# A change to a kernel

A Trainium2 kernel in Tile. Each change is traced through the code before it is run; then its result is given, and at the end why.

## The inputs

From the reference program:

~~~python
D_MODEL = 1024
BATCH = 1
SEQ = 512
DEPTH = 2
N_MIXERS = 2
N_HGRN_LAYERS = (DEPTH + 1) // 2
N_ATTN_LAYERS = DEPTH // 2
HGRN_EXPAND = 128
HGRN_HEADS = D_MODEL // HGRN_EXPAND
HGRN_KEY_DIM = HGRN_EXPAND
HGRN_VAL_DIM = D_MODEL // HGRN_HEADS
HGRN_QK_WIDTH = HGRN_HEADS * HGRN_KEY_DIM
HGRN_V_WIDTH = HGRN_HEADS * HGRN_VAL_DIM
HGRN_IN_WIDTH = 2 * HGRN_QK_WIDTH + 2 * HGRN_V_WIDTH
HGRN_CHUNK = 64
ATTN_HEAD_DIM = 128
DILATED_GROUPS = ((128, 1), (512, 4), (2048, 16))
HEADS_PER_GROUP = 4
N_GROUPS = len(DILATED_GROUPS)
ATTN_HEADS = HEADS_PER_GROUP * N_GROUPS
ATTN_WIDTH = ATTN_HEADS * ATTN_HEAD_DIM
ROPE_THETA = 10000.0
D_FF = ((8 * D_MODEL // 3 + 255) // 256) * 256
NORM_EPS = 1e-6
DEPTH_2 = 1
NSA_HEADS = 8
NSA_KV_GROUPS = 2
NSA_HPG = NSA_HEADS // NSA_KV_GROUPS
NSA_HEAD_DIM = 64
N_NSA_BRANCH = 3
CMP_LEN = 32
CMP_STRIDE = 16
CMP_HIDDEN = 128
SLC_LEN = 64
SLC_TOPK = 16
WINDOW = 512
Q_BLOCK = 128
FORCE_SCORE = 1.0e4
GLA_HEADS = 4
GLA_DK = 64
def setup_inputs(seed=0):
    out = dict(first_inputs(seed))
    for name, value in second_inputs(seed + 1).items():
        if name != "x":
            out[name + "_2"] = value
    return out
def setup_inputs(seed=0):
    import zlib
    import numpy as np
    out = dict(_drawn_inputs(seed))
    spreads = {}
    factors = {'hgrn_out_norm': 3.049,
     'norm_mix_2': 3.783,
     'cmp_pe_k_2': 8.0,
     'cmp_pe_v_2': 22.821,
     'gla_gate_b_2': 3.461,
     'gla_norm_2': 7.57,
     'norm_ffn_2': 12.243}
    for name, (base, spread) in spreads.items():
        noise = np.random.default_rng([zlib.crc32(name.encode()), seed]).standard_normal(out[name].shape)
        drawn = base * np.exp(spread * noise) if base else spread * noise
        out[name] = jnp.asarray(drawn.astype(out[name].dtype))
    for name, factor in factors.items():
        out[name] = (out[name] * factor).astype(out[name].dtype)
    return out
~~~

## The kernel

This version passes the check below. Parts that the changes do not touch are left out, as marked.

~~~python
from collections import deque
import numpy as np
import concourse.bass as bass
import concourse.tile as tile
from concourse import mybir
F32 = mybir.dt.float32
F32R = mybir.dt.float32r
U8 = mybir.dt.uint8
AF = mybir.ActivationFunctionType
ALU = mybir.AluOpType
AX = mybir.AxisListType
S = 512
D = 1024
KD = 8
# ... lines 15 to 18 left out
UNIT = 1024
# ... lines 20 to 39 left out
def weight_plan():
    plan = []
    def fm(name, ks, tiles, lead=1):
        out = []
        groups = [tiles[:lead]] + [[t] for t in tiles[lead:]]
        for grp in groups:
            for k in ks:
                for t in grp:
                    out.append((name, k, t))
        return out
    def cols(o, n=128):
        return np.arange(o, o + n)
    def ffn(name_in, name_down, name_up=None):
        out = []
        for half in range(2):
# ... lines 55 to 62 left out
    for p in range(4):
# ... lines 64 to 77 stand in the diff
    o_kv = 512
# ... lines 79 to 86 left out
    tiles = [cols(o_kv), cols(o_kv + 128)]
# ... lines 88 to 90 left out
    for half in range(2):
        c += [("win2", k, tok[half * 404:half * 404 + 404]) for k in range(KD)]
    qrows = nsa_rows()
    tiles = [cols(o_kv + 256), cols(o_kv + 512)]
    tiles += [qrows[j * 128:j * 128 + 128] for j in range(4)]
# ... lines 96 to 104 stand in the diff
    return plan
def plan_units(chunks):
# ... lines 107 to 114 left out
    if cur:
# ... lines 116 to 122 stand in the diff
        self.sp_p = ctx.enter_context(tc.tile_pool(name="w_split", bufs=self.SPLIT))
# ... lines 124 to 131 left out
        self.raw, self.split = {}, {}
        self.at, self.pos, self.idx = 0, 0, 0
# ... lines 134 to 151 left out
            raw = self.raw_p.tile([128, UNIT], F32, name="w_raw", tag="w_raw")
# ... lines 153 to 155 left out
    def take(self, n):
        ap, widths, w = self.units[self.at]
        if self.idx == 0:
            self.split.pop(self.at - 1, None)
            self.ahead(self.at)
        assert widths[self.idx] == n, (self.at, self.idx, widths, n)
        hi, lo = self.split[self.at]
        r = hi[:, self.pos:self.pos + n], lo[:, self.pos:self.pos + n]
        self.idx += 1
        self.pos += n
        if self.idx == len(widths):
            self.at, self.idx, self.pos = self.at + 1, 0, 0
        return r
class Program:
    def __init__(self, tc, ctx, I, O, dbg=None):
        self.tc, self.nc, self.I, self.O = tc, tc.nc, I, O
        self.dbg_aps = dbg or {}
        nc = self.nc
# ... lines 174 to 193 stand in the diff
        return self.acc_p.tile([128, 512], F32, name="acc", tag="acc")
    def mx(self, shape=(128, 512)):
        return self.mx_p.tile(list(shape), F32, name="mx", tag="mx")
    def ms(self, shape=(128, 512)):
        return self.ms_p.tile(list(shape), F32, name="ms", tag="ms")
# ... lines 199 to 220 stand in the diff
            self.hooks.popleft()()
        if not self.hooks:
            for e in self.evq:
                e()
            self.evq = []
    def mm3(self, out, a, b, first, last):
# ... lines 227 to 247 stand in the diff
        self.n_acc = [None, None]
    def norm_feed(self, k, fast=False):
# ... lines 250 to 256 stand in the diff
        scales = [1.0] if self.n_pre is None else [1.0, self.n_pre[:, k:k + 1]]
        for i, sc in enumerate(scales):
            if self.n_acc[i] is None:
                self.n_acc[i] = self.s2("sq_acc")
                self.a.activation(self.n_acc[i], x, AF.Square, scale=sc)
            else:
                sq = self.s2("sq")
                self.a.activation(sq, x, AF.Square, scale=sc)
                e = self.v if k == KD - 1 else self.g
                e.tensor_add(self.n_acc[i], self.n_acc[i], sq)
    def norm_stats(self):
        ps = self.ms()
# ... lines 269 to 285 left out
    def rsqrt_small(self, src):
        rt, r = self.sm("rt"), self.sm("r")
        self.a.activation(rt, src, AF.Sqrt, scale=1.0 / D, bias=self.eps)
        self.v.reciprocal(r, rt)
        return r
# ... lines 291 to 297 stand in the diff
        self.v.tensor_copy(self.r_bc, self.bcast(self.r_tok))
        if self.after_norm:
# ... lines 300 to 316 stand in the diff
        nc.gpsimd.dma_start(self.cst, I["consts"])
        self.ones = self.const.tile([128, 128], F32, name="ones")
        nc.vector.memset(self.ones, 1.0)
        self.eps = self.const.tile([128, 1], F32, name="eps")
        nc.vector.memset(self.eps, EPS)
        c = {n: self.cst[:, a:b] for n, (a, b) in CC.items()}
        self.c = c
        self.ident = c["ident"]
        self.lvl = self.const.tile([128, 384], U8, name="lvl")
        self.win_mask = self.cst[:, CC["causal"][0] + 384:CC["prev"][1]]
        self.V = {n: self.vec[:, a:b] for n, (a, b) in VC.items()}
    def decay(self, Q, K, T, Vj, gain, done):
# ... lines 329 to 335 stand in the diff
        ps = [self.mx((128, 2, 2, 128)) for _ in range(2)]
        for c in range(4):
# ... lines 338 to 350 stand in the diff
            Tv = T.rearrange("p a (n two) -> p a n two", two=2)
# ... lines 352 to 366 left out
            else:
                dst = Sd.rearrange("p a c (n two h) -> p (a c) n two h", two=2, h=h)[:, :, :, 1, :]
                mk = self.lvl[:, None, 64 * li:64 * li + 64].to_broadcast([128, 8, 64]).rearrange("p a (n h) -> p a n h", h=h)
                v.copy_predicated(dst, mk, ps.rearrange("p a c (n h) -> p (a c) n h", h=h))
# ... lines 371 to 377 stand in the diff
                self.mm(ps[:, es, b], K[:, i, 256 * b:256 * b + 128], Q[:, es, 256 * b + 128:256 * b + 256])
# ... lines 379 to 416 stand in the diff
        lg = self.V["lb"].rearrange("p (r k) -> p r k", r=3)
        mxl, ex = self.sm("lb_m", (128, 8)), self.const.tile([128, 3, 8], F32, name="lb_e")
# ... lines 419 to 425 left out
        v.reciprocal(lb, lb)
# ... lines 427 to 433 stand in the diff
            a.activation(sg, t, AF.Sigmoid)
            return t, sg
        for p in range(4):
            Q, K, F = self.s4("Q"), self.s4("K"), self.s4("F")
            V = self.s4("V", (128, 4, 256))
            banks = [self.acc_p.tile([128, 2, 256], F32, name="accv", tag="acc") for _ in range(2)]
            for k in range(KD):
                w = self.W.take(256)
                for b in range(4):
                    uh, ul = (t[:, 128 * b:128 * b + 128] for t in self.u[k])
                    out = banks[b // 2][:, b % 2]
# ... lines 445 to 451 stand in the diff
                    a.activation(V[:, b], banks[b // 2][:, b % 2], AF.Copy, scale=self.r_tok[:, b:b + 1])
            def evac_qf(i, ps, Q=Q, K=K, F=F, p=p):
                e, h = i % 2, 2 * p + i % 2
                t, sg = swish(ps, "qf")
                if i < 2:
                    g.tensor_mul(Q[:, e], t, sg)
                else:
                    v.tensor_scalar(F[:, e], sg, om[:, h:h + 1], lb[:, h:h + 1], op0=ALU.mult, op1=ALU.add)
                    v.tensor_scalar(K[:, e], F[:, e], -1.0, 1.0, op0=ALU.mult, op1=ALU.add)
# ... lines 461 to 491 stand in the diff
        self.nc.gpsimd.dma_start(cosr, self.I["rope"][0])
        self.nc.gpsimd.dma_start(sinr, self.I["rope"][1])
        perm = [self.s2("perm", (128, 4, 128)) for _ in range(2)]
# ... lines 495 to 502 stand in the diff
        def scores(gi, q, k, st):
            w = 256 if gi == 0 else 128
            nb = 2 if gi == 0 else 1
            P = self.s4("P", (128, 4, w)) if gi == 0 else self.s2("P", (128, 4, w))
# ... lines 507 to 523 left out
            v.tensor_scalar(nm, m, -scale, None, op0=ALU.mult)
            for b in range(4):
# ... lines 526 to 541 stand in the diff
            for gi in range(3):
                P, nm, l = st[gi]
                dst = lse0 if gi == 0 else L[:, gi]
                a.activation(dst, l, AF.Ln)
# ... lines 546 to 552 stand in the diff
            v.tensor_copy(L[:, 0], ps[:, 0:4])
            mxl, sl = self.sm("mxl"), self.sm("sl")
# ... lines 555 to 563 left out
            for gi in range(3):
                v.reciprocal(rl[gi], st[gi][2])
# ... lines 566 to 572 stand in the diff
            Y, c0 = self.sm("Y", (128, 4, 4)), self.sm("c0")
            v.tensor_mul(Y, ps[:, 0:16].rearrange("p (b r) -> p b r", r=4), self.c["rsel"][:, None, :].to_broadcast([128, 4, 4]))
            v.tensor_reduce(c0, Y, axis=AX.X, op=ALU.add)
            v.tensor_mul(rl[0], rl[0], c0)
# ... lines 577 to 606 stand in the diff
                gi, w = divmod(i, 3)
# ... lines 608 to 614 stand in the diff
                v.tensor_mul(t2[0:64], ps[64:128], sinr[64:128])
                v.tensor_mul(t2[64:128], ps[0:64], sinr[0:64])
# ... lines 617 to 634 stand in the diff
        ident = self.ident
        g1 = self.V["final"]
        def residual():
            ps = self.bcast(self.r1_tok)
# ... lines 639 to 645 stand in the diff
        swap = self.s2("swap", (128, 512))
# ... lines 647 to 667 stand in the diff
            sg, hid = self.s2("sg", (128, 2, 31)), self.s2("hid", (128, 2, 32))
# ... lines 669 to 675 stand in the diff
                for e in range(2):
                    v.tensor_copy(kc[64 * e:64 * e + 64, e], ps[64 * e:64 * e + 64, e])
            else:
                ps = self.mx((64, 64))
# ... lines 680 to 686 stand in the diff
            g.memset(GQ[j][0:64, 1], 0.0)
            g.memset(GQ[j][64:128, 0], 0.0)
        def evac_1(i, ps):
            r = self.r_bc
            if i < 2:
                st = self.s4("st", (128, 2, 512))
                n = 496
                v.tensor_mul(st[0:64, 0, 0:n], ps[0:64, 0:n], r[0:64, 0:n])
# ... lines 695 to 701 stand in the diff
                for e in range(2):
                    sl = slice(64 * e, 64 * e + 64)
# ... lines 704 to 710 stand in the diff
            for k in range(KD):
                w = self.W.take(404)
                for b in range(4):
                    uh, ul = (z[:, 128 * b:128 * b + 128] for z in self.u[k])
                    out = banks[b][:, 0:404]
# ... lines 716 to 723 stand in the diff
                if half == 0:
                    a.activation(VS[:, b], banks[b][:, 0:256], AF.Copy, scale=r)
                    a.activation(GL[:, b], banks[b][:, 256:296], AF.Copy, scale=r)
# ... lines 727 to 742 stand in the diff
                z, e = self.s2("z"), self.s2("e")
                v.tensor_scalar(z, ps, self.V["gb"][:, j:j + 1], None, op0=ALU.add)
                v.scalar_tensor_tensor(e, z, -1.0, z, op0=ALU.mult, op1=ALU.max)
                a.activation(e, e, AF.Exp, scale=-1.0)
                a.activation(e, e, AF.Ln, bias=self.ones[:, 0:1])
# ... lines 748 to 782 stand in the diff
            q = qraw[j]
            ps = self.mx((128, 4, 2, 32))
            for i in range(4):
                self.mm(ps[:, i], q[:, 128 * i:128 * i + 128], kc)
            P = self.s2("Pc", (128, 4, 2, 32))
            m, l = self.sm("cm", (128, 4, 2)), self.sm("cl", (128, 4, 2))
            cadd, cmul = (self.c[n].rearrange("p (i n) -> p i n", n=32)[:, :, None, :].to_broadcast([128, 4, 2, 32]) for n in ("cadd", "cmul"))
            v.tensor_add(P, ps, cadd)
            v.tensor_reduce(m, P, axis=AX.X, op=ALU.max)
            v.tensor_sub(P, P, m[:, :, :, None].to_broadcast([128, 4, 2, 32]))
            a.activation(P, P, AF.Exp)
            v.tensor_reduce(l, P, axis=AX.X, op=ALU.add)
            v.reciprocal(l, l)
# ... lines 796 to 818 stand in the diff
                ps = self.mx()
                p = self.s2("P")
# ... lines 821 to 827 stand in the diff
# ... lines 828 to 836 left out
        def pt_stage(P):
            blocks = [(3, kb) for kb in range(4)] + [(2, kb) for kb in range(3)] + [(1, 0), (1, 1), (0, 0)]
            out = {}
            for n, b0 in enumerate((0, 4, 8)):
# ... lines 841 to 847 stand in the diff
        def pv_stage(j, e, br, PT, w):
# ... lines 849 to 854 left out
            dst = oa[j][:, :, 64 * e:64 * e + 64]
            g.tensor_add(dst, dst, tmp)
# ... lines 857 to 863 stand in the diff
            sc, pt = {}, {}
# ... lines 865 to 931 stand in the diff
        for half in range(2):
            hh = [None] * FH
            sr = {}
            def evac_up(i, ps):
                if i % 2 == 0:
                    gs, sg = self.s2("gs"), self.s2("sg")
                    v.tensor_mul(gs, ps, self.r_bc)
                    a.activation(sg, gs, AF.Silu)
                    g.tensor_mul(sg, sg, self.r_bc)
                    sr[i // 2] = sg
                else:
                    h = self.s2("h")
                    v.tensor_mul(h, ps, sr.pop(i // 2))
                    hh[i // 2] = self.split(h, "h")
# ... lines 946 to 957 left out
        gn = self.V["final2"]
# ... lines 959 to 962 left out
    def run(self, ctx, stop=None):
        self.setup()
        self.W = Weights(self.tc, ctx, self.I)
# ... lines 966 to 982 left out
        self.ffn(None, pre=self.V["final"], gain=g12)
# ... lines 984 to 1066 left out
        small.append(np.concatenate([f[n][0], f[n][0]], axis=1))
# ... lines 1068 to 1080 left out
    I = {n[3:]: nc.dram_tensor(n, a.shape, mybir.dt.from_np(a.dtype), kind="ExternalInput").ap() for n, a in arrays.items()}
# ... lines 1082 to 1087 left out
~~~

## The check

Each version is built for the chip and then run in the instruction-level simulator with its race detector on. The run must end, and the outputs must be finite and agree with the reference within bounds. A version can fail by a data race, a semaphore race, a deadlock, NaN or inf, wrong values, a read of memory that it has not written, or a refusal by the build. The simulator fills memory that was never written with NaN and refuses most reads of bytes that still belong to an earlier tile. Tile gives a tile its slot at its first write; tiles of one tag take their slots in the order in which the code first writes them, while other ready work may be reordered; a deadlock over slots is found when the kernel is built. The race detector takes semaphore waits and drains, with what follows from them, as order. Queue order serves between TensorE's matmuls and transposes, except in the row-tile case below; on another engine it does not order a compute instruction's write after an earlier compute instruction's read, whatever the distance. It also counts as data races, when nothing orders them, two engines on one PSUM bank and 32-partition quadrant, reads included; two matmuls from different row tiles of one tiling mode into one bank and quadrant; and two Pool instructions in which different Q7 cores both read or both write the same 16 partitions, the cores being counted from each operand's start partition. A wait on an engine's compute instruction covers its earlier compute instructions. Most reads of SBUF or PSUM bytes last written under another tensor's name are refused, padding included.

## Change 1, to the kernel above

~~~diff
--- before.py
+++ after.py
@@ -64,14 +64,14 @@
         c += [("hin", k, cols(2048 + p * 256, 256)) for k in range(KD)]
         c += fm("hin", range(KD), [cols(p * 256), cols(p * 256 + 128), cols(1024 + p * 256), cols(1024 + p * 256 + 128)])
     c += fm("hin", range(KD), [cols(3072 + h * 128) for h in range(8)])
-    c += fm("hout", range(KD), [cols(m * 128) for m in range(8)], 2)
+    c += fm("hout", range(KD), [cols(m * 128) for m in range(8)], 4)
     plan.append(("hgrn", c))
     plan.append(("ffn0", ffn("fin0", "fdn0")))
     c = []
     for t in range(4):
         tiles = [cols(w * 1536 + (g * 4 + t) * 128) for g in range(3) for w in range(3)]
         c += fm("qkv", range(KD), tiles, 2 if t == 0 else 1)
-    c += fm("aout", [4 * g + t for t in range(4) for g in range(3)], [cols(m * 128) for m in range(8)], 2)
+    c += fm("aout", [4 * g + t for t in range(4) for g in (1, 2, 0)], [cols(m * 128) for m in range(8)], 4)
     plan.append(("attn", c))
     plan.append(("ffn1", ffn("fin1", "fdn1")))
     c = []
@@ -96,9 +96,9 @@
     tiles += [cols(o_rg + h * 128) for h in range(4)]
     tiles += [cols(o_mg + i * 1024 + m * 128) for m in range(8) for i in range(2)]
     c += fm("win2", range(KD), tiles)
-    for m in range(8):
-        c += fm("upn", range(4), [cols(m * 128)])
-        c += fm("upg", range(4), [cols(m * 128)])
+    for m in range(0, 8, 2):
+        c += fm("upg", range(4), [cols(m * 128), cols(m * 128 + 128)], 2)
+        c += fm("upn", range(4), [cols(m * 128), cols(m * 128 + 128)], 2 if m == 0 else 1)
     c += fm("wout2", range(KD), [cols(m * 128) for m in range(8)], 2)
     plan.append(("blk2", c))
     plan.append(("ffn2", ffn("fin2", "fdn2")))
@@ -116,7 +116,7 @@
         units.append((cur, w))
     return units
 class Weights:
-    RAW, SPLIT = 4, 3
+    RAW, SPLIT = 3, 3
     def __init__(self, tc, ctx, aps):
         self.nc = tc.nc
         self.raw_p = ctx.enter_context(tc.tile_pool(name="w_raw", bufs=self.RAW))
@@ -174,20 +174,22 @@
         self.v, self.a, self.g, self.t = nc.vector, nc.scalar, nc.gpsimd, nc.tensor
         PS = bass.MemoryType.PSUM
         self.const = ctx.enter_context(tc.tile_pool(name="const", bufs=1))
-        self.p2 = ctx.enter_context(tc.tile_pool(name="p2", bufs=54))
-        self.p4 = ctx.enter_context(tc.tile_pool(name="p4", bufs=11))
+        self.p2 = ctx.enter_context(tc.tile_pool(name="p2", bufs=27))
+        self.p4 = ctx.enter_context(tc.tile_pool(name="p4", bufs=26))
         self.small = ctx.enter_context(tc.tile_pool(name="small", bufs=24))
         self.acc_p = ctx.enter_context(tc.tile_pool(name="acc", bufs=4, space=PS))
         self.mx_p = ctx.enter_context(tc.tile_pool(name="mx", bufs=3, space=PS))
         self.ms_p = ctx.enter_context(tc.tile_pool(name="ms", bufs=1, space=PS))
-        self.bg, self.hooks, self.evq = deque(), deque(), []
-        self.blocks = 0
+        self.bg, self.hooks, self.evq = [], deque(), []
+        self.now = 0.0
         self.after_norm = None
-        self.every = 4
     def s2(self, name, shape=(128, 512), dt=F32):
         return self.p2.tile(list(shape), dt, name=name, tag="s2")
     def s4(self, name, shape=(128, 2, 512), dt=F32):
         return self.p4.tile(list(shape), dt, name=name, tag="s4")
+    def pair(self, name):
+        t = self.s4(name, dt=F32R)
+        return t[:, 0], t[:, 1]
     def sm(self, name, shape=(128, 4)):
         return self.small.tile(list(shape), F32, name=name, tag="sm")
     def acc(self):
@@ -199,22 +201,25 @@
     def dbg(self, name, ap):
         if name in self.dbg_aps:
             self.nc.gpsimd.dma_start(self.dbg_aps[name], ap)
-    def tick(self, n=1):
-        for _ in range(n):
-            while self.bg:
-                try:
-                    next(self.bg[0])
-                    break
-                except StopIteration:
-                    self.bg.popleft()
+    def spawn(self, gen, delay=0.0, first=False):
+        ent = [gen, self.now + delay]
+        self.bg.insert(0, ent) if first else self.bg.append(ent)
+    def step(self, ent):
+        self.now = max(self.now, ent[1])
+        try:
+            ent[1] = self.now
+            ent[1] = next(ent[0]) + self.now
+        except StopIteration:
+            self.bg.remove(ent)
+    def tick(self):
+        for ent in self.bg:
+            if ent[1] <= self.now:
+                return self.step(ent)
+    def force(self):
+        self.step(min(self.bg, key=lambda e: e[1]))
     def drain(self):
         while self.bg:
-            self.tick()
-    def count(self):
-        self.blocks += 1
-        if self.blocks >= self.every:
-            self.blocks = 0
-            self.tick()
+            self.force()
     def tile_end(self, evacs):
         self.evq += evacs
         if self.hooks:
@@ -227,21 +232,26 @@
         self.t.matmul(out, a[1], b[0], start=first, stop=False, skip_group_check=True)
         self.t.matmul(out, a[0], b[0], start=False, stop=False, skip_group_check=True)
         self.t.matmul(out, a[0], b[1], start=False, stop=last, skip_group_check=True)
+        self.now += 0.64
     def mm(self, out, a, b, first=True, last=True):
         self.t.matmul(out, a, b, start=first, stop=last, skip_group_check=True)
-    def gemm(self, xs, M, evac, lead=1, tick=True):
+        self.now += 0.214
+    def tr(self, out, a):
+        self.t.transpose(out, a, self.ident)
+        self.now += 0.107
+    def gemm(self, xs, M, evac, lead=1, ms=None):
         K = len(xs)
         groups = [list(range(lead))] + [[m] for m in range(lead, M)]
         for grp in groups:
             accs = {m: self.acc() for m in grp}
             for k in range(K):
+                if callable(xs[k]):
+                    xs[k] = xs[k]()
                 for m in grp:
-                    w = self.W.take(128)
-                    self.mm3(accs[m], w, xs[k], k == 0, k == K - 1)
+                    self.mm3(accs[m], self.W.take(128), xs[k], k == 0, k == K - 1)
                     if k == K - 1 and m == grp[-1]:
                         self.tile_end([lambda m=m, ps=accs[m]: evac(m, ps) for m in grp])
-                    if tick:
-                        self.count()
+                    self.tick()
     def norm_begin(self, gain, pre=None, operands=True):
         self.n_gain, self.n_pre, self.n_ops = gain, pre, operands
         self.u = [None] * KD
@@ -250,7 +260,7 @@
         x = self.x[k]
         if self.n_ops:
             gn = self.n_gain[:, k:k + 1]
-            hi, lo = self.s2("u_hi", dt=F32R), self.s2("u_lo", dt=F32R)
+            hi, lo = self.pair("u")
             self.a.activation(hi, x, AF.Copy, scale=gn)
             self.v.scalar_tensor_tensor(lo, x, gn, hi.bitcast(F32), op0=ALU.mult, op1=ALU.subtract)
             self.u[k] = (hi, lo)
@@ -291,7 +301,7 @@
     def bcast(self, col):
         ps = self.ms()
         for b in range(4):
-            self.t.transpose(ps[:, 128 * b:128 * b + 128], col[:, b:b + 1].to_broadcast([128, 128]), self.ident)
+            self.tr(ps[:, 128 * b:128 * b + 128], col[:, b:b + 1].to_broadcast([128, 128]))
         return ps
     def norm_bc(self):
         self.r_bc = self.s2("r_bc")
@@ -300,17 +310,19 @@
             self.after_norm()
             self.after_norm = None
     def split(self, src, name):
-        hi, lo = self.s2(name + "_hi", dt=F32R), self.s2(name + "_lo", dt=F32R)
+        hi, lo = self.pair(name)
         self.a.copy(hi, src)
         self.v.tensor_sub(lo, src, hi.bitcast(F32))
         return hi, lo
-    def setup(self):
-        nc, I = self.nc, self.I
+    def load_x(self):
         self.x = []
         for k in range(KD):
             x = self.s2("x")
-            nc.scalar.dma_start(x, I["xt"][k])
+            self.nc.scalar.dma_start(x, self.I["xt"][k])
             self.x.append(x)
+    def setup(self):
+        nc, I = self.nc, self.I
+        self.load_x()
         self.vec = self.const.tile([128, NVEC], F32, name="vec")
         nc.gpsimd.dma_start(self.vec, I["vecs"])
         self.cst = self.const.tile([128, NCONST], F32, name="cst")
@@ -329,7 +341,7 @@
         v, a, g = self.v, self.a, self.g
         nk = K.shape[1]
         Sd = self.s4("Sd", (128, 2, 4, 128))
-        So = [self.s4("So", (128, 768)) for _ in range(2)]
+        S1, S2 = self.s2("S1", (128, 2, 2, 128)), self.s4("S2", (128, 2, 2, 256))
         heads = [(slice(i, i + 1), i) for i in range(2)] if nk == 2 else [(slice(0, 2), 0)]
         def sides(X, h):
             return X.rearrange("p a (n two h) -> p a n two h", two=2, h=h)
@@ -338,13 +350,13 @@
             sl = slice(128 * c, 128 * c + 128)
             for es, i in heads:
                 self.mm(ps[c // 2][:, es, c % 2], K[:, i, sl], Q[:, es, sl])
-        for i in range(2):
-            v.tensor_mul(Sd[:, :, 2 * i:2 * i + 2], ps[i], self.ident[:, None, None, :].to_broadcast([128, 2, 2, 128]))
         if nk == 2:
             v.tensor_mul(Q, Q, T)
         else:
             v.tensor_mul(Q, Q, T.to_broadcast([128, 2, S]))
-        yield
+        for i in range(2):
+            v.tensor_mul(Sd[:, :, 2 * i:2 * i + 2], ps[i], self.ident[:, None, None, :].to_broadcast([128, 2, 2, 128]))
+        yield 3.5
         for li, h in enumerate((1, 2, 4, 8, 16, 32, 64)):
             n = S // (2 * h)
             Qv, Kv = sides(Q, h), sides(K, h)
@@ -371,7 +383,7 @@
             Tn = self.s2("T", (128, nk, n))
             g.tensor_mul(Tn, Tv[:, :, :, 0], Tv[:, :, :, 1])
             T = Tn
-            yield
+            yield 3.2
         ps = self.mx((128, 2, 2, 128))
         for b in range(2):
             for es, i in heads:
@@ -379,38 +391,40 @@
         Tv = T.rearrange("p a (n two) -> p a n two", two=2)
         v.tensor_mul(Q[:, :, 384:512], Q[:, :, 384:512], Tv[:, :, 1, 0:1].to_broadcast([128, 2, 128]))
         v.tensor_mul(K[:, :, 0:128], K[:, :, 0:128], Tv[:, :, 0, 1:2].to_broadcast([128, nk, 128]))
-        for e in range(2):
-            a.copy(So[e].rearrange("p (i t) -> p i t", t=128)[:, 0:6:5, :], ps[:, e])
-        yield
+        a.copy(S1, ps)
+        yield 2.5
         for j in range(2):
             ps = self.mx((128, 2, 256))
             for es, i in heads:
                 self.mm(ps[:, es], K[:, i, 128 * j:128 * j + 128], Q[:, es, 256:512])
-            for e in range(2):
-                a.copy(So[e][:, 128 + 256 * j:384 + 256 * j], ps[:, e])
-        yield
+            a.copy(S2[:, :, j], ps)
+        yield 4.0
+        o = []
         for e in range(2):
-            ps = self.decay_pv(lambda j: Vj(e, j), lambda j: Sd[:, e, j], So[e])
-            sq = self.s2("o_sq")
+            ps = self.decay_pv([Vj(e, j) for j in range(4)], Sd[:, e], S1[:, e], S2[:, e])
+            sq, oe = self.s2("o_sq"), self.s2("o")
             a.activation(sq, ps, AF.Square)
-            yield
-            done(e, self.head_norm(ps, sq, gain))
-            yield
-    def decay_pv(self, Vj, Sdj, So):
+            v.tensor_copy(oe, ps)
+            o.append((oe, sq))
+            yield 2.0 * e
+        for e in range(2):
+            done(e, self.head_norm(*o[e], gain))
+            yield 4.0
+    def decay_pv(self, V, Sd, S1, S2):
         ps = self.mx()
-        lo = (0, 384, 640, 768)
         for j in range(4):
-            self.mm(ps[:, 128 * j:128 * j + 128], Vj(j), Sdj(j), j == 0, True)
-            if j < 3:
-                self.mm(ps[:, 128 * j + 128:512], Vj(j), So[:, lo[j]:lo[j + 1]], False, True)
+            self.mm(ps[:, 128 * j:128 * j + 128], V[j], Sd[:, j], j == 0, True)
+            if j % 2 == 0:
+                self.mm(ps[:, 128 * j + 128:128 * j + 256], V[j], S1[:, j // 2], False, True)
+            if j < 2:
+                self.mm(ps[:, 256:512], V[j], S2[:, j], False, True)
         return ps
-    def head_norm(self, ps, sq, gain):
+    def head_norm(self, o, sq, gain):
         p2 = self.ms()
         self.mm(p2, self.ones, sq)
-        rt, rn, o = self.s2("rt"), self.s2("rn"), self.s2("o")
-        self.a.activation(rt, p2, AF.Sqrt, scale=1.0 / 128, bias=self.eps)
-        self.v.reciprocal(rn, rt)
-        self.v.scalar_tensor_tensor(o, ps, gain, rn, op0=ALU.mult, op1=ALU.mult)
+        self.a.activation(sq, p2, AF.Sqrt, scale=1.0 / 128, bias=self.eps)
+        self.v.reciprocal(sq, sq)
+        self.v.scalar_tensor_tensor(o, o, gain, sq, op0=ALU.mult, op1=ALU.mult)
         return o
     def hgrn(self):
         v, a, g = self.v, self.a, self.g
@@ -427,7 +441,6 @@
         v.tensor_mul(lb, lb, ex[:, 0])
         v.tensor_scalar(om, lb, -1.0, 1.0, op0=ALU.mult, op1=ALU.add)
         o = [None] * 8
-        og = [None] * 8
         def swish(ps, name):
             t, sg = self.s2(name + "_t"), self.s2(name + "_s")
             v.tensor_mul(t, ps, self.r_bc)
@@ -445,7 +458,7 @@
                     self.mm(out, ul, w[0], k == 0 and b % 2 == 0, False)
                     self.mm(out, uh, w[0], False, False)
                     self.mm(out, uh, w[1], False, k == KD - 1)
-                if k % 2 == 1 and k < KD - 1:
+                if k < KD - 1:
                     self.tick()
             def evac_v(V=V, banks=banks):
                 for b in range(4):
@@ -461,31 +474,37 @@
             self.tile_end([evac_v])
             self.tick()
             self.gemm(self.u, 4, evac_qf)
-            self.bg.append(self.decay(
+            self.spawn(self.decay(
                 Q, K, F, lambda e, j, V=V: V[:, j, 128 * e:128 * e + 128], self.V["hg"],
                 lambda e, r, p=p: o.__setitem__(2 * p + e, r),
-            ))
+            ), 3.5)
+        og, gs = [None] * 8, [None] * 8
+        def gate_head(h):
+            v.tensor_mul(o[h], o[h], gs[h])
+            og[h] = self.split(o[h], "og")
         def evac_g(h, ps):
-            t, sg = swish(ps, "g")
+            t, gs[h] = swish(ps, "g")
+            g.tensor_mul(gs[h], t, gs[h])
+            for i in range(h):
+                if og[i] is None and o[i] is not None:
+                    gate_head(i)
+        def operand(h):
             while o[h] is None:
-                self.tick()
-            g.tensor_mul(sg, t, sg)
-            og1 = self.s2("og")
-            v.tensor_mul(og1, o[h], sg)
-            og[h] = self.split(og1, "og")
+                self.force()
+            if og[h] is None:
+                gate_head(h)
+            return og[h]
         self.gemm(self.u, 8, evac_g)
-        self.drain()
-        self.dbg("hgrn_o", og[3][0].bitcast(F32))
-        self.residual_gemm(og, "ffn0")
-    def residual_gemm(self, xs, gain_name, lead=2, norm=True, pre=None, gain=None, tick=True):
-        self.norm_begin(self.V[gain_name] if gain is None else gain, pre=pre)
+        self.u = None
+        self.load_x()
+        self.residual_gemm([lambda h=h: operand(h) for h in range(8)], "ffn0", lead=4)
+    def residual_gemm(self, xs, gain_name, lead=2):
+        self.norm_begin(self.V[gain_name])
         def evac(m, ps):
             self.v.tensor_add(self.x[m], self.x[m], ps)
-            if norm:
-                self.norm_feed(m)
-        self.gemm(xs, 8, evac, lead=lead, tick=tick)
-        if norm:
-            self.hooks.extend([self.norm_stats, self.norm_bc])
+            self.norm_feed(m)
+        self.gemm(xs, 8, evac, lead=lead)
+        self.hooks.extend([self.norm_stats, self.norm_bc])
     def attn(self):
         v, a, g, t = self.v, self.a, self.g, self.t
         cosr, sinr = self.s2("cosr"), self.s2("sinr")
@@ -495,8 +514,8 @@
         for i in range(2):
             self.nc.gpsimd.dma_start(perm[i], self.I["perm"][i])
         def tables():
-            g.tensor_mul(cosr, cosr, self.r_bc)
-            g.tensor_mul(sinr, sinr, self.r_bc)
+            v.tensor_mul(cosr, cosr, self.r_bc)
+            v.tensor_mul(sinr, sinr, self.r_bc)
         self.after_norm = tables
         scale = 128.0 ** -0.5
         o = {}
@@ -526,16 +545,16 @@
                 n = w if b or gi else 128
                 a.activation(P[:, b, 0:n], P[:, b, 0:n], AF.Exp, bias=nm[:, b:b + 1], scale=scale, accum_out=l[:, b:b + 1])
             st[gi] = (P, nm, l)
-            yield
+            yield 0.0
         def values(gi, vT, st):
             ps = self.mx((128, 4, 128))
             vv = vT.rearrange("p (i r) -> p r i", r=4) if gi else vT.rearrange("p (b i) -> p b i", b=4)
             for b in range(4):
-                t.transpose(ps[:, b], vv[:, b], self.ident)
-            V = self.s2("V", (128, 4, 128))
+                self.tr(ps[:, b], vv[:, b])
+            V = self.s4("V", (128, 4, 128))
             a.copy(V, ps)
             st["v", gi] = V
-            yield
+            yield 0.0
         def merge(hg, st):
             L = self.sm("L", (128, 3, 4))
             lse0 = self.sm("lse0")
@@ -546,7 +565,7 @@
                 v.tensor_sub(dst, dst, nm)
             X = self.sm("X", (128, 4, 4))
             v.tensor_mul(X, lse0[:, :, None].to_broadcast([128, 4, 4]), self.c["rsel"][:, None, :].to_broadcast([128, 4, 4]))
-            yield
+            yield 3.0
             ps = self.ms()
             for b in range(4):
                 self.mm(ps[:, 0:4], perm[0][:, b], X[:, b], b == 0, b == 3)
@@ -566,7 +585,7 @@
             for gi in (1, 2):
                 v.tensor_mul(rl[gi], rl[gi], L[:, gi])
                 v.tensor_mul(st[gi][0], st[gi][0], rl[gi][:, :, None].to_broadcast([128, 4, 128]))
-            yield
+            yield 5.5
             ps = self.ms()
             for b in range(4):
                 self.mm(ps[:, 4 * b:4 * b + 4], perm[1][:, b], L[:, 0])
@@ -577,30 +596,31 @@
             for b in range(4):
                 n = 256 if b else 128
                 v.tensor_scalar(st[0][0][:, b, 0:n], st[0][0][:, b, 0:n], rl[0][:, b:b + 1], None, op0=ALU.mult)
+            oh = self.s4("o_hg")
             for gi in (1, 2, 0):
-                yield
                 P, V = st[gi][0], st["v", gi]
                 PT = []
                 for half in range(2 if gi == 0 else 1):
                     ps = self.mx((128, 4, 128))
                     b0 = half
                     for b in range(b0, 4):
-                        t.transpose(ps[:, b], P[:, b, 128 * half:128 * half + 128], self.ident)
+                        self.tr(ps[:, b], P[:, b, 128 * half:128 * half + 128])
                     pt = self.s2("PT", (128, 4, 128))
                     (a.copy if half else v.tensor_copy)(pt[:, b0:4], ps[:, b0:4])
                     PT.append(pt)
-                yield
+                yield 2.5
                 ps = self.mx((128, 4, 128))
                 for b in range(4):
                     self.mm(ps[:, b], V[:, b], PT[0][:, b], b == 0, True)
                     if gi == 0 and b:
                         self.mm(ps[:, b], V[:, b - 1], PT[1][:, b], False, True)
-                ot = self.s2("o_t")
+                ot = oh[:, gi] if gi < 2 else self.s2("o_t")
                 if gi:
                     a.copy(ot.rearrange("p (i r) -> p r i", r=4), ps)
                 else:
                     a.copy(ot, ps.rearrange("p b i -> p (b i)"))
                 o[hg, gi] = ot
+                yield 0.0
         for hg in range(4):
             st, qk = {}, {}
             def evac(i, ps, st=st, qk=qk):
@@ -608,7 +628,7 @@
                 if w == 2:
                     vT = self.s2("vT")
                     v.tensor_mul(vT, ps, self.r_bc)
-                    self.bg.append(values(gi, vT, st))
+                    self.spawn(values(gi, vT, st), 2.0)
                     return
                 t1, t2 = self.s2("t1"), self.s2("t2")
                 v.tensor_mul(t1, ps, cosr)
@@ -617,18 +637,16 @@
                 g.tensor_add(t1, t1, t2)
                 qk[w] = t1
                 if w == 1:
-                    self.bg.append(scores(gi, qk[0], qk[1], st))
+                    self.spawn(scores(gi, qk[0], qk[1], st), 5.0)
             self.gemm(self.u, 9, evac, lead=2 if hg == 0 else 1)
-            self.bg.append(merge(hg, st))
+            self.spawn(merge(hg, st), 9.0)
         self.u = None
-        oh = []
-        for hg in range(4):
-            for gi in range(3):
-                while (hg, gi) not in o:
-                    self.tick()
-                oh.append(self.split(o.pop((hg, gi)), "ao"))
-        self.drain()
-        self.residual_gemm(oh, "ffn1")
+        def operand(hg, gi):
+            while (hg, gi) not in o:
+                self.force()
+            return self.split(o.pop((hg, gi)), "ao")
+        order = [(hg, gi) for hg in range(4) for gi in (1, 2, 0)]
+        self.residual_gemm([lambda i=i: operand(*i) for i in order], "ffn1", lead=4)
     def block2(self):
         v, a, g, t = self.v, self.a, self.g, self.t
         nc, I = self.nc, self.I
@@ -639,7 +657,7 @@
             for k in range(KD):
                 v.scalar_tensor_tensor(self.x[k], self.x[k], g1[:, k:k + 1], ps, op0=ALU.mult, op1=ALU.mult)
                 if k % 2:
-                    yield
+                    yield 1.0
         tab = [self.s2("tab") for _ in range(2)]
         for i in range(2):
             nc.gpsimd.dma_start(tab[i], I["rope2"][i])
@@ -647,21 +665,21 @@
         nc.gpsimd.dma_start(swap, I["small"])
         perm, w2 = swap[:, 0:128], [swap[:, 128:256], swap[:, 256:384]]
         pe = [swap[:, 384:400], swap[:, 400:416]]
-        gw2 = self.s2("gw2", (16, 256))
+        gw2 = self.const.tile([16, 256], F32, name="gw2")
         nc.gpsimd.dma_start(gw2, I["gw2"])
         w1 = []
         for i in range(2):
             w1.append([self.s4("w1", (128, 8, 128)) for _ in range(2)])
             for h in range(2):
                 nc.gpsimd.dma_start(w1[i][h], I["w1"][i, :, 8 * h:8 * h + 8])
-        self.after_norm = lambda: self.bg.appendleft(residual())
-        kc, vc = self.s2("kc", (128, 2, 32)), self.s2("vc", (64, 128))
+        self.after_norm = lambda: self.spawn(residual(), 2.0)
+        kc, vc = self.const.tile([128, 2, 32], F32, name="kc"), self.const.tile([64, 128], F32, name="vc")
         def compress(i, st):
             v.memset(kc if i == 0 else vc, 0.0)
             sv = st.rearrange("p g (n l) -> p g n l", l=16)
             sh = sv[:, :, 0:31]
             g.tensor_add(sh, sh, pe[i][:, None, None, :].to_broadcast([128, 2, 31, 16]))
-            yield
+            yield 4.0
             ps = self.mx((128, 2, 31))
             for l in range(16):
                 self.mm(ps, w1[i][l // 8][:, l % 8], sv[:, :, 0:31, l], l == 0, l == 15)
@@ -669,7 +687,7 @@
             a.activation(sg, ps, AF.Sigmoid)
             v.memset(hid[:, :, 31:32], 0.0)
             v.tensor_mul(hid[:, :, 0:31], ps, sg)
-            yield
+            yield 3.0
             if i == 0:
                 ps = self.mx((128, 2, 32))
                 self.mm(ps, w2[0], hid)
@@ -680,7 +698,7 @@
                 self.mm(ps, hid.rearrange("p g n -> p (g n)"), w2[1][:, 0:64])
                 for e in range(2):
                     v.tensor_copy(vc[32 * e:32 * e + 32, 64 * e:64 * e + 64], ps[32 * e:32 * e + 32])
-            yield
+            yield 0.0
         GK, GF = self.s4("GK"), self.s4("GF")
         GQ = [self.s4("GQ") for _ in range(2)]
         for j in range(2):
@@ -695,7 +713,7 @@
                 v.tensor_mul(st[0:64, 1, 0:n], ps[64:128, 0:n], r[64:128, 0:n])
                 v.tensor_mul(st[64:128, 0, 0:n], ps[0:64, 16:512], r[0:64, 16:512])
                 v.tensor_mul(st[64:128, 1, 0:n], ps[64:128, 16:512], r[64:128, 16:512])
-                self.bg.append(compress(i, st))
+                self.spawn(compress(i, st), 0.0)
             elif i % 2 == 0:
                 v.tensor_mul(GK[:, i // 2 - 1], ps, r)
             else:
@@ -704,7 +722,7 @@
                     v.scalar_tensor_tensor(GQ[i // 2 - 1][sl, e], ps[sl], 0.125, r[sl], op0=ALU.mult, op1=ALU.mult)
         self.gemm(self.u, 6, evac_1, lead=2)
         VS = self.s4("VS", (128, 4, 256))
-        GL = self.s2("GL", (128, 4, 40))
+        GL = self.const.tile([128, 4, 40], F32, name="GL")
         VG = [self.s4("VG", (128, 2, 512)) for _ in range(2)]
         for half in range(2):
             banks = [self.acc() for _ in range(4)]
@@ -716,8 +734,8 @@
                     self.mm(out, ul, w[0], k == 0, False)
                     self.mm(out, uh, w[0], False, False)
                     self.mm(out, uh, w[1], False, k == KD - 1)
-                if k < KD - 1:
-                    self.tick()
+                    if k < KD - 1 and b % 2:
+                        self.tick()
             for b in range(4):
                 r = self.r_tok[:, b:b + 1]
                 vg = VG[b // 2][:, b % 2]
@@ -727,16 +745,23 @@
                     a.activation(vg[:, 0:108], banks[b][:, 296:404], AF.Copy, scale=r)
                 else:
                     a.activation(vg[:, 108:512], banks[b][:, 0:404], AF.Copy, scale=r)
-        gates = self.s2("gates", (128, 4, 24))
-        go = [None] * 4
+        gates = self.const.tile([128, 4, 24], F32, name="gates")
+        go, rs, obf = [None] * 4, [None] * 4, [None] * 4
+        def gla_done(h, o):
+            go[h] = o
+            gla_gate(h)
+        def gla_gate(h):
+            if go[h] is not None and rs[h] is not None:
+                obf[h] = rs[h]
+                v.tensor_mul(obf[h], go[h], rs[h])
         def gla():
             a.activation(gates, GL[:, :, 0:24], AF.Sigmoid)
             ps = self.mx()
             for b in range(4):
-                t.transpose(ps[0:16, 128 * b:128 * b + 128], GL[:, b, 24:40], ident)
+                self.tr(ps[0:16, 128 * b:128 * b + 128], GL[:, b, 24:40])
             lrT = self.s2("lrT", (16, 512))
             v.tensor_copy(lrT, ps[0:16])
-            yield
+            yield 2.5
             for j in range(2):
                 ps = self.mx()
                 self.mm(ps, gw2[:, 128 * j:128 * j + 128], lrT)
@@ -748,35 +773,41 @@
                 v.tensor_scalar(z, z, 0.0, None, op0=ALU.min)
                 g.tensor_sub(z, z, e)
                 a.activation(GF[:, j], z, AF.Exp, scale=1.0 / 16)
-            yield
-            gens = [
-                self.decay(
+            for j in range(2):
+                self.spawn(self.decay(
                     GQ[j], GK[:, j:j + 1], GF[:, j:j + 1],
                     lambda e, i, j=j: VG[i // 2][:, i % 2, 256 * j + 128 * e:256 * j + 128 * e + 128],
-                    self.V["gn"], lambda e, r, j=j: go.__setitem__(2 * j + e, r),
-                )
-                for j in range(2)
-            ]
-            while gens:
-                for x in list(gens):
-                    try:
-                        next(x)
-                    except StopIteration:
-                        gens.remove(x)
-                yield
-        self.bg.append(gla())
-        kr, qr, qraw = [None] * 2, [None] * 4, [None] * 4
+                    self.V["gn"], lambda e, r, j=j: gla_done(2 * j + e, r),
+                ), 7.0)
+            yield 0.0
+        self.spawn(gla(), 3.0)
+        KS, QS, qraw = [None] * 2, [None] * 4, [None] * 4
         oa = [None] * 4
         oan = [None] * 4
-        def rope(raw, dst, i):
+        def rope(raw, i):
             ps = self.mx()
             self.mm(ps, perm, raw)
             o, t2 = self.s2("rot"), self.s2("rot2")
             v.tensor_mul(t2, ps, tab[1])
             g.tensor_mul(o, raw, tab[0])
             g.tensor_add(o, o, t2)
-            dst[i] = o
-            yield
+            if i < 2:
+                KS[i] = [self.s4("ks", dt=F32R) for _ in range(2)]
+            else:
+                QS[i - 2] = self.s4("qs", dt=F32R)
+            for e in range(2):
+                sl, ot = slice(64 * e, 64 * e + 64), slice(64 - 64 * e, 128 - 64 * e)
+                if i < 2:
+                    st = KS[i][e]
+                    a.copy(st[sl, 0], o[sl])
+                    a.copy(st[ot, 0], o[sl])
+                    v.tensor_sub(st[sl, 1], o[sl], st[sl, 0].bitcast(F32))
+                    v.tensor_sub(st[ot, 1], o[sl], st[sl, 0].bitcast(F32))
+                else:
+                    st = QS[i - 2][:, e]
+                    a.copy(st[sl], o[sl])
+                    v.tensor_sub(st[ot], o[sl], st[sl].bitcast(F32))
+            yield 0.0
         def gate(j, br):
             return gates.rearrange("p i (e j r) -> p i e j r", e=2, j=4)[:, :, :, j, br]
         def cmp_attn(j):
@@ -796,23 +827,23 @@
             v.tensor_mul(l, l, gate(j, 0))
             g.tensor_mul(P, P, cmul)
             v.tensor_mul(P, P, l[:, :, :, None].to_broadcast([128, 4, 2, 32]))
-            yield
+            yield 7.0
             ps = self.mx((64, 4, 128))
             for i in range(4):
-                t.transpose(ps[:, i], P[:, i].rearrange("p e n -> p (e n)"), ident)
+                self.tr(ps[:, i], P[:, i].rearrange("p e n -> p (e n)"))
             PT = self.s2("PcT", (64, 4, 128))
             v.tensor_copy(PT, ps)
-            yield
+            yield 2.0
             ps = self.mx((128, 4, 128))
             for i in range(4):
                 self.mm(ps[:, i], PT[:, i], vc)
             oa[j] = self.s2("oa", (128, 4, 128))
             a.copy(oa[j], ps)
-            yield
+            qraw[j] = None
+            yield 0.0
         causal = self.c["causal"]
         def sc_stage(j, e, br):
-            sl = slice(64 * e, 64 * e + 64)
-            q, k = qr[j], kr[br]
+            q, k = QS[j][:, e], KS[br][e]
             m, l, nm = self.sm("m"), self.sm("l"), self.sm("nm")
             P, off = [], []
             for grp in ((3,), (2,), (1, 0)):
@@ -821,7 +852,8 @@
                 o = 0
                 for i in grp:
                     n = 128 * (i + 1)
-                    self.mm(ps[:, o:o + n], q[sl, 128 * i:128 * i + 128], k[sl, 0:n])
+                    self.mm(ps[:, o:o + n], q[:, 128 * i:128 * i + 128], k[:, 0, 0:n], True, False)
+                    self.mm(ps[:, o:o + n], q[:, 128 * i:128 * i + 128], k[:, 1, 0:n], False, True)
                     P.append((i, p[:, o:o + n], ps[:, o:o + n]))
                     o += n
             for i, p, ps in P:
@@ -841,7 +873,7 @@
                 grp = blocks[b0:b0 + 4]
                 ps, pt = self.mx((128, 4, 128)), self.s2("PT", (128, 4, 128))
                 for x, (i, kb) in enumerate(grp):
-                    t.transpose(ps[:, x], P[i][:, 128 * kb:128 * kb + 128], ident)
+                    self.tr(ps[:, x], P[i][:, 128 * kb:128 * kb + 128])
                     out[i, kb] = pt[:, x]
                 (a.copy if n == 1 else v.tensor_copy)(pt[:, 0:len(grp)], ps[:, 0:len(grp)])
             return out
@@ -857,7 +889,7 @@
         def to_features(j):
             ps = self.mx()
             for i in range(4):
-                t.transpose(ps[:, 128 * i:128 * i + 128], oa[j][:, i], ident)
+                self.tr(ps[:, 128 * i:128 * i + 128], oa[j][:, i])
             oan[j] = self.split(ps, "oan")
         def nsa():
             jobs = [(j, e, br) for j in range(4) for e in range(2) for br in range(2)]
@@ -865,67 +897,73 @@
             for n in range(len(jobs) + 3):
                 if n < len(jobs):
                     sc[n] = sc_stage(*jobs[n])
-                    yield
+                    yield GAP
                 if 0 <= n - 1 < len(jobs):
                     P, w = sc.pop(n - 1)
                     pt[n - 1] = pt_stage(P), w
-                    yield
+                    yield GAP
                 if 0 <= n - 2 < len(jobs):
                     pv_stage(*jobs[n - 2], *pt.pop(n - 2))
-                    yield
+                    yield GAP
                 if n >= 6 and (n - 6) % 4 == 0:
                     to_features((n - 6) // 4)
-                    yield
-        rs, mg = [None] * 4, [None] * 8
-        ob = [None] * 4
-        def gla_out():
-            for h in range(4):
-                o = self.s2("gob")
-                v.tensor_mul(o, go[h], rs[h])
-                ob[h] = self.split(o, "ob")
-                yield
+                    yield 0.0
+        GAP = 1.6
+        mg = [None] * 8
         def evac_2(i, ps):
             r = self.r_bc
             if i < 2:
                 raw = self.s2("kraw")
                 v.tensor_mul(raw, ps, r)
-                self.bg.append(rope(raw, kr, i))
+                self.spawn(rope(raw, i), 2.0)
             elif i < 6:
                 j = i - 2
                 qraw[j] = self.s2("qraw")
                 v.scalar_tensor_tensor(qraw[j], ps, 0.125, r, op0=ALU.mult, op1=ALU.mult)
-                self.bg.append(rope(qraw[j], qr, j))
-                self.bg.append(cmp_attn(j))
+                self.spawn(rope(qraw[j], i), 2.0)
+                self.spawn(cmp_attn(j), 2.0)
             elif i < 10:
                 h = i - 6
-                rs[h], sg = self.s2("rs"), self.s2("rsg")
-                v.tensor_mul(rs[h], ps, r)
-                a.activation(sg, rs[h], AF.Sigmoid)
-                g.tensor_mul(rs[h], rs[h], sg)
+                t1, sg = self.s2("rs"), self.s2("rsg")
+                v.tensor_mul(t1, ps, r)
+                a.activation(sg, t1, AF.Sigmoid)
+                g.tensor_mul(t1, t1, sg)
+                rs[h] = t1
+                gla_gate(h)
                 if h == 3:
-                    self.bg.append(gla_out())
-                    self.bg.append(nsa())
+                    self.spawn(nsa(), 3.0)
             else:
                 m, s = divmod(i - 10, 2)
                 if s == 0:
                     mg[m] = self.s4("mg")
                 v.tensor_mul(mg[m][:, s], ps, r)
         self.gemm(self.u, 26, evac_2)
-        self.drain()
         self.u = None
+        def ob(h):
+            while obf[h] is None:
+                self.force()
+            return self.split(obf[h], "ob")
+        def oa_t(j):
+            while oan[j] is None:
+                self.force()
+            return oan[j]
+        xg, xn = [lambda h=h: ob(h) for h in range(4)], [lambda j=j: oa_t(j) for j in range(4)]
         merged = []
-        for m in range(8):
-            pair = []
-            def evac_up(_, ps, pair=pair):
-                pair.append(ps)
+        accs = {}
+        def merge(m):
+            pn, pg = accs[m]
             a.activation(mg[m], mg[m], AF.Sigmoid)
-            self.gemm(oan, 1, evac_up)
-            self.gemm(ob, 1, evac_up)
-            v.tensor_mul(mg[m][:, 0], pair[0], mg[m][:, 0])
-            v.tensor_mul(mg[m][:, 1], pair[1], mg[m][:, 1])
-            s = self.s2("merged")
-            g.tensor_add(s, mg[m][:, 0], mg[m][:, 1])
-            merged.append(self.split(s, "mr"))
+            v.tensor_mul(mg[m][:, 0], pn, mg[m][:, 0])
+            v.tensor_mul(mg[m][:, 1], pg, mg[m][:, 1])
+            g.tensor_add(mg[m][:, 0], mg[m][:, 0], mg[m][:, 1])
+            merged.append(self.split(mg[m][:, 0], "mr"))
+        for m in range(0, 8, 2):
+            ng, nn = [], []
+            self.gemm(xg, 2, lambda _, ps: ng.append(ps), lead=2)
+            self.gemm(xn, 2, lambda _, ps: nn.append(ps), lead=2 if m == 0 else 1)
+            for i in range(2):
+                accs[m + i] = nn[i], ng[i]
+                merge(m + i)
         self.residual_gemm(merged, "ffn2")
     def ffn(self, gain_name, pre=None, gain=None, operands=True):
         v, a, g = self.v, self.a, self.g
~~~

### Trace

1. Hunks in order.
- `weight_plan`: `hout` and `aout` lead 4, `aout` k order (1, 2, 0), `upg`/`upn` in pairs of m. `RAW` 4 to 3.
- Pools: `p2` 54 to 27 slots of 2 KiB, `p4` 11 to 26 of 4 KiB. `hi`/`lo` pairs now share one s4 tile.
- Scheduling: `spawn`, `step`, `tick`, `force` with a modelled clock `now`. `gemm` takes callable operands.
- `load_x` is called twice. `decay` has `S1` (s2) and `S2` (s4) for `So`, and `o`, `sq` leave PSUM before the head norm.
- `hgrn`: gates applied lazily. `attn`: tables on VectorE, `V` and `o_hg` in s4, lazy operands.
- `block2`: `gw2`, `kc`, `vc`, `GL`, `gates` in const; stacked `KS`/`QS`; lazy `ob`/`oa_t`; merge by pairs.

2. Weight order. `fm(..., 4)` emits for each k the tiles 0 to 3, then tiles 4 to 7 one by one. `gemm(lead=4)` takes in that order. For `aout`, k is `4*g+t` with g in (1, 2, 0), and `order` lists (hg, gi) alike. For m=0, `upg` lead 2 then `upn` lead 2 match `gemm(xg, 2, lead=2)` and `gemm(xn, 2, lead=2)`; for m=2, 4, 6 the second is lead 1 on both sides. All widths are 128, so the assert in `take` holds.

3. Does a lead of 4 overrun PSUM? The pools are acc 4, mx 3, ms 1: eight banks. Four accumulators fill acc; generators forced by `operand` use only mx and ms. In block2, two `ng` and two `nn` make four, read by `merge` before the next pair's first write. `residual` holds the one ms bank across three yields of 1.0; the next visible ms user in that phase is `head_norm`, tens of microseconds later. That leaves no cycle over banks.

4. `decay_pv`. Old `So` was [b0 128 | j0 256 | j1 256 | b1 128]. Now j=0 puts `S1[:,0]` into 128:256 and `S2[:,0]` into 256:512; j=1 puts `S2[:,1]` into 256:512; j=2 puts `S1[:,1]` into 384:512. The same products. Only the j=0 diagonal matmul starts, clearing the bank's bits; other first writes overwrite and later ones add, the rule the Trainium skill's PSUM page gives. `S1` is 512 floats (2 KiB), `S2` 1024 (4 KiB): both fit. Moving `v.tensor_mul(Q, Q, T)` ahead of the `Sd` products leaves it behind the matmuls that read `Q`.

5. Stacked scores. K tile: row 0 holds hi in both halves, row 1 lo in both. Q tile: hi in `sl`, lo in `ot`. Two K=128 matmuls sum (qhi+qlo)·khi + (qhi+qlo)·klo, which is the full product. All four writes of a K tile and both of a Q tile precede use. `v.tensor_sub(st[ot], o[sl], st[sl]...)` has both inputs at one start partition, so no two-quadrant input pair arises. Operands are both F32R, n at most 512 columns.

6. Gating. `gla_gate` runs from `gla_done` and from evac h; only the later call finds both set, so the multiply happens once. In hgrn, `operand(h)` forces until `o[h]` exists; `gs[7]` is set by the last `evac_g`. The second `load_x` gives new tiles with the input, and the old ones' last use was the first norm.

7. s4 slots (26): can program order need more? hgrn: u 8, two running decays 2×6, new V, Q, K, F: 24. Gate phase: u 8, decays 12, og 4, then 6 freed as og grows. ffn: u 8 + h 11 = 19 (D_FF 2816, halves of 11). attn: u 8, V up to 6, P 2, o_hg 4 = 20; then 12 operand pairs plus 8 new u = 20.

8. block2 s4. Around the `S2` write: u 8, VS 1, VG 2, GK 1, GQ 2, Sd 2, S2 2, KS 4, QS 4 = 26, with GF dead after the first level replaced T. Exactly 26, on the assumption that `mg[0]` is not written yet. By the clock, decays become due near 14; seven levels of 3.2 plus matmul time put `S2` near 54. Modelled matmul time of the decays also stretches the gemm, so i=10 falls beyond 75. GK, GQ, Sd, S2 and VG then die. Later: u 8 + KS 4 + QS 4 + VS 1 + mg 8 = 25, and each QS[j] dies before oan[j] is written. It fits, with no slack at the first point.

9. s2 slots (27). attn: x 8, r_bc, cosr, sinr, perm 2 = 13; three earlier `o_t`, old P 2, PT, q, k, t2 reach about 22. New P of group 1 follows the old merge, which ends about 25 into the 46 of gemm time.

10. block2 s2. During the decay ends: x 8, r_bc 1, oa 4, o/sq 8, a few rs: about 25; tab and swap die with the last rope. In nsa, at most: P(n) 3, PT(n-1) 3, PT(n-2) 3 and the accumulation temporary 1 = 10, with x 8, r_bc 1, oa 4, rs 4: 27. Again equal to the pool. The lines making that temporary and the decay level body are left out. nsa starts after i=9, when the decays have ended by the clock; decays also come first in `bg`.

11. Do generators find their inputs? `scores` is due before `merge`, and `force` takes the earliest due. `cmp_attn(3)` sets `oa[3]` before nsa reaches j=3. `force` on an empty list needs an absent result with no generator, which no printed path gives.

12. Space. p2+p4 go from 152 to 158 KiB, RAW gives back 4 KiB, const adds 1024+256+512+640+384 = 2816 bytes: growth 4.75 KiB. The total cannot be formed: NCONST, NVEC and the split tile are left out.

13. Removed parameters (`tick`, `norm`, `pre`, `gain`, `count`) appear in no printed caller. The calls in ffn at 946 to 957 are left out.

14. Weighing: arithmetic, weight order and PSUM use all close. What remains is a slot deadlock at the tight counts, 26 of 26 and 27 of 27, or lack of space; neither is shown by the printed lines. The riskiest count is that of nsa over 27 slots, closed by `r_bc` 1 + x 8 + oa 4 + rs 4 + at most 10 with decays finished. The forecast is a pass, with deadlock as the main alternative.

Verdict before the run: it passes the check (chance of passing: 70 in 100).

### Result

The version passed the check.

## Why change 1 passed

A near version deadlocked:

~~~text
DeadlockException: Deadlock detected!
Tile P_11341 (needed by I-11354, InstCustomDveAnt from kernel.py::855) is waiting for a slot of tag 's2' of pool 'p2' (bufs=27); all of that tag's slots are held by PT_11310, PT_11317, PT_11324, P_11268, P_11272, P_11276, o_10971, o_10987, o_11008, o_11031, oa_10764, oa_11042, oa_11111, oa_11254, r_bc_9894, rs_10957, rs_11063, rs_11130, rs_11183, x_2233, x_2235, x_2237, x_2239, x_2241, x_2243, x_2245, x_2247.
[cut]
~~~

From that version to this one (the hunks that bear on the fault; 5 others are left out):

~~~diff
--- before.py
+++ after.py
@@ -748,5 +747,12 @@
                     a.activation(vg[:, 108:512], banks[b][:, 0:404], AF.Copy, scale=r)
         gates = self.const.tile([128, 4, 24], F32, name="gates")
-        go = [None] * 4
+        go, rs, obf = [None] * 4, [None] * 4, [None] * 4
+        def gla_done(h, o):
+            go[h] = o
+            gla_gate(h)
+        def gla_gate(h):
+            if go[h] is not None and rs[h] is not None:
+                obf[h] = rs[h]
+                v.tensor_mul(obf[h], go[h], rs[h])
         def gla():
             a.activation(gates, GL[:, :, 0:24], AF.Sigmoid)
@@ -772,5 +778,5 @@
                     GQ[j], GK[:, j:j + 1], GF[:, j:j + 1],
                     lambda e, i, j=j: VG[i // 2][:, i % 2, 256 * j + 128 * e:256 * j + 128 * e + 128],
-                    self.V["gn"], lambda e, r, j=j: go.__setitem__(2 * j + e, r),
+                    self.V["gn"], lambda e, r, j=j: gla_done(2 * j + e, r),
                 ), 7.0)
             yield 0.0
@@ -919,8 +925,10 @@
             elif i < 10:
                 h = i - 6
-                rs[h], sg = self.s2("rs"), self.s2("rsg")
-                v.tensor_mul(rs[h], ps, r)
-                a.activation(sg, rs[h], AF.Sigmoid)
-                g.tensor_mul(rs[h], rs[h], sg)
+                t1, sg = self.s2("rs"), self.s2("rsg")
+                v.tensor_mul(t1, ps, r)
+                a.activation(sg, t1, AF.Sigmoid)
+                g.tensor_mul(t1, t1, sg)
+                rs[h] = t1
+                gla_gate(h)
                 if h == 3:
                     self.spawn(nsa(), 3.0)
@@ -933,8 +941,7 @@
         self.u = None
         def ob(h):
-            while go[h] is None:
+            while obf[h] is None:
                 self.force()
-            v.tensor_mul(rs[h], go[h], rs[h])
-            return self.split(rs[h], "ob")
+            return self.split(obf[h], "ob")
         def oa_t(j):
             while oan[j] is None:
~~~

The place that the message names is tag `s2`, 27 slots, during `nsa`. In the near version `gla_done` did not exist: `go.__setitem__` only stored the head outputs, and `v.tensor_mul(rs[h], go[h], rs[h])` stood in `ob`, which is called after `self.gemm(self.u, 26, evac_2)`. Four `o` tiles therefore stayed live beside four `rs` tiles through the score stages.

The message lists x 8, r_bc 1, oa 4, rs 4, o 4, P 3 and PT 3, which is 27. The next score tile, `P_11341`, finds no slot. The read that would release an `o` comes later in the code than that write.

Here `gla_done` and `evac_2` both call `gla_gate`. Whichever comes second runs `v.tensor_mul(obf[h], go[h], rs[h])` into the `rs` tile, so each `o` ends there and 23 tiles remain at that point. The printed stage order then needs P(n) 3, P(n-1) 3 and PT(n-2) 3, or 9, since the first new PT is written only after the transposes that last read the first P(n-1) tile; with x 8, r_bc 1, oa 4 and rs 4 that is 26, the temporary in the left-out lines apart.

The deciding rule is that under this kernel's `tc.manual_schedule()` each engine issues its instructions in the order written, so a VectorE write that waits for a slot holds up a later VectorE read that would free one; that a slot deadlock is found at build comes from the check's text and the message. No program resulted from the near version.

On a chip. No chip run of this version is shown, and a pass in the simulator leaves that open.

The trace in hindsight. The forecast was right. Step 10 decided it: 8 + 1 + 4 + 4 + 10 = 27 adds up, and it leaves out `o` rightly. Step 6 had read `gla_gate` but only for "the multiply happens once", not as the line that frees four slots.

Step 10 took its tenth slot from a left-out temporary; the printed P and PT order reaches 9, and whether the temporary adds one to that is in lines left out. That the decays end in time was a clock estimate, settled by the pass.

Step 8's "Exactly 26" is an estimate too. The pass shows that 26 slots suffice, not that the count is exact. The pass settles the space doubt of step 12.

To carry over. When a pool shrinks while generators overlap, count the tag's live tiles at each stage, and ask where each finished result has its last read. A product postponed to its consumer keeps both factors in slots.
